# A change to a kernel

A Trainium2 kernel in Tile for eight cores. Each change is traced through the code before it is run; then its result is given, and at the end why.

## The inputs

From the reference program:

~~~python
D_MODEL = 2048
BATCH = 1
SEQ = 1024
DEPTH = 1
DEC_BATCH = 1
DEC_SEQ = 256
PAST_LEN = 128
GRID_W = 64
NA_HEADS = 8
NA_HEAD_DIM = 128
NA_WIDTH = NA_HEADS * NA_HEAD_DIM
NA_WIN_ROWS = 8
NA_WIN_COLS = 16
ML_HEADS = 4
ML_HEAD_DIM = 256
ML_WIDTH = ML_HEADS * ML_HEAD_DIM
ML_CHUNK = 64
ML_CONV_W = 5
MIX_WIDTH = NA_WIDTH + ML_WIDTH
N_GATE_COLS = 2 * 2 * ML_HEADS
PROJ_COLS = 4 * NA_WIDTH + 5 * ML_WIDTH + N_GATE_COLS
RMS_EPS = 1e-6
kernel_name = 'hymba_na2d_mlstm_bidir_encoder'
_drawn_inputs = setup_float32
def setup_float32(seed: int = 0) -> dict:
    key = jax.random.key(0)
    ks = jax.random.split(key, 12)
    nrm = jax.random.normal
    x_prompt = nrm(ks[0], (BATCH, SEQ, D_MODEL), jnp.float32)
    x_sample = nrm(ks[1], (DEC_BATCH, DEC_SEQ, D_MODEL), jnp.float32)
    ln_w = 1.0 + 0.02 * nrm(ks[2], (DEPTH, D_MODEL), jnp.float32)
    w_in = nrm(ks[3], (DEPTH, D_MODEL, PROJ_COLS), jnp.float32) * (D_MODEL ** -0.5)
    na_rpb = 0.1 * nrm(ks[4], (DEPTH, NA_HEADS, 2 * NA_WIN_ROWS - 1, 2 * NA_WIN_COLS - 1), jnp.float32)
    ml_conv_w = nrm(ks[5], (DEPTH, ML_CONV_W, 2 * ML_WIDTH), jnp.float32) * (ML_CONV_W ** -0.5)
    ml_conv_b = 0.02 * nrm(ks[6], (DEPTH, 2 * ML_WIDTH), jnp.float32)
    ig_b = 0.1 * nrm(ks[7], (DEPTH, 2, 1, ML_HEADS), jnp.float32)
    fg_b = jnp.linspace(3.0, 6.0, ML_HEADS, dtype=jnp.float32)[None, None, None, :] + 0.1 * nrm(ks[8], (DEPTH, 2, 1, ML_HEADS), jnp.float32)
    ml_gate_b = jnp.concatenate([ig_b, fg_b], axis=2)
    ml_norm_w = 1.0 + 0.02 * nrm(ks[9], (DEPTH, ML_WIDTH), jnp.float32)
    w_out = nrm(ks[10], (DEPTH, MIX_WIDTH, D_MODEL), jnp.float32) * (MIX_WIDTH ** -0.5)
    final_norm_w = 1.0 + 0.02 * nrm(ks[11], (D_MODEL,), jnp.float32)
    return {'x_prompt': x_prompt, 'x_sample': x_sample, 'ln_w': ln_w, 'w_in': w_in, 'na_rpb': na_rpb,
            'ml_conv_w': ml_conv_w, 'ml_conv_b': ml_conv_b, 'ml_gate_b': ml_gate_b, 'ml_norm_w': ml_norm_w,
            'w_out': w_out, 'final_norm_w': final_norm_w}
def setup_float32(seed=0):
    import zlib
    import numpy as np
    out = dict(_drawn_inputs(seed))
    spreads = {}
    factors = {'ln_w': 6.038, 'na_rpb': 7.48, 'ml_conv_b': 8.0, 'ml_norm_w': 8.0, 'final_norm_w': 2.903}
    for name, (base, spread) in spreads.items():
        noise = np.random.default_rng([zlib.crc32(name.encode()), seed]).standard_normal(out[name].shape)
        drawn = base * np.exp(spread * noise) if base else spread * noise
        out[name] = __import__('jax').numpy.asarray(drawn.astype(out[name].dtype))
    for name, factor in factors.items():
        out[name] = (out[name] * factor).astype(out[name].dtype)
    return out
def setup_inputs():
    return {k: jnp.asarray(v).astype(jnp.bfloat16) for k, v in setup_float32(0).items()}
~~~

## The kernel

This version passes the check below. Parts that the changes do not touch are left out, as marked.

~~~python
import math
import concourse.tile as tile
import concourse.bass as bass
from concourse import mybir
from concourse.kernels.custom_comms import collective as ccol
from concourse.masks import make_identity
A = mybir.AluOpType
F = mybir.ActivationFunctionType
AX = mybir.AxisListType
bf = mybir.dt.bfloat16
f32 = mybir.dt.float32
G8 = [list(range(8))]
PAIRS = [[0, 1], [2, 3], [4, 5], [6, 7]]
LN64 = math.log(64.0)
NEG = -1.0e30
TT = 1280
NCH = [(0, 512), (512, 512), (1024, 256)]
def input_shard_spec():
    return {
        "na_rpb": (None, ("core_a", "core_b", "hbm"), None, None),
        "ml_gate_b": (None, None, None, ("core_a", "core_b")),
        "ml_norm_w": (None, ("core_a", "core_b", "hbm")),
    }
# ... lines 24 to 29 stand in the diff
    pidv = V.partition_id()
    w_in = ins["w_in"][0].rearrange("(k p) c -> p k c", p=128)
    w_out = ins["w_out"][0].rearrange("(k p) c -> p k c", p=128)
    d_rs = nc.dram_tensor("d_rs", [TT], f32)
    d_g2 = nc.dram_tensor("d_g2", [2, TT], f32)
    d_rpb = nc.dram_tensor("d_rpb", [15, 128], bf)
    d_ai = [nc.dram_tensor(f"d_ai{i}", [128, TT], bf) for i in range(2)]
    d_ao = [nc.dram_tensor(f"d_ao{i}", [256, TT], bf) for i in range(2)]
    with tc.sbuf_pool(name="sb", bufs=1) as sb, tc.psum_pool(name="pj", bufs=8) as pj, \
            tc.manual_schedule(engines={mybir.EngineType.PE, mybir.EngineType.SP}):
        def tl(shape, dt, name, tag=None, bufs=None):
            kw = {}
            if tag is not None:
                kw["tag"] = tag
            if bufs is not None:
                kw["bufs"] = bufs
            return sb.tile(shape, dt, name=name, **kw)
        def ps_tile(name):
            return pj.tile([128, 512], f32, name=name, tag="pj")
        def tp_tile(name):
            return pj.tile([128, 512], f32, name=name, tag="pj")[:].bitcast(bf)
        xT = tl([128, 16, TT], bf, "xT", tag="xT", bufs=1)
        w1 = tl([128, 16, 384], bf, "w1", tag="w1", bufs=1)
        w3a = tl([128, 16, 272], bf, "w3a", tag="w3", bufs=1)
        w2 = tl([128, 16, 256], bf, "w2", tag="w2", bufs=1)
# ... lines 55 to 57 left out
        with nc.allow_non_contiguous_dma(reason="small"):
            S.dma_start(out=lnb[:], in_=ins["ln_w"][0].rearrange("(k p) -> p k", p=128))
        V.tensor_copy(out=lnw[:], in_=lnb[:])
# ... lines 61 to 76 left out
        Q.dma_start(out=w3a[:, :, 128:256], in_=w_in[:, :, bass.ds(pid * 128 + 6144, 128)])
        with nc.allow_non_contiguous_dma(reason="gate columns"):
            Q.dma_start(out=w3a[:, :, 256:272], in_=w_in[:, :, 9216:9232])
        Q.dma_start(out=w3a[:, :, 0:128], in_=w_in[:, :, bass.ds(pid * 128 + 2048, 128)])
        idb = tl([128, 128], bf, "idb")
        make_identity(nc, idb[:])
        idf = tl([128, 128], f32, "idf")
# ... lines 84 to 86 left out
        nln = tl([128, 1], f32, "nln")
# ... lines 88 to 90 left out
        P.memset(ss[:], 1.0)
        S.activation(sqt[:, 0:2048], xo[:, 0, :], F.Square, accum_out=ss[:, 0:1])
        S.activation(sqt[0:32, 0:2048], xo[0:32, 1, :], F.Square, accum_out=ss[0:32, 1:2])
        V.tensor_scalar(out=ss[:], in0=ss[:], scalar1=1.0 / 2048, scalar2=1e-6, op0=A.mult, op1=A.add)
        P.tensor_tensor(out=ss[:], in0=ss[:], in1=nhalf[:, 0:2], op=A.pow)
        rg = tl([128, 8, 2], f32, "rg")
        with tc.collective(replica_groups=G8, shared_outs=[rg[:]], sems=1) as cc:
# ... lines 98 to 113 stand in the diff
        rp = tl([15, 128], bf, "rp")
        P.memset(rp[:], 0.0)
        with nc.allow_non_contiguous_dma(reason="small"):
            for i in range(2):
                Q.dma_start(out=cwb[:, i, 0:5], in_=ins["ml_conv_w"][0].rearrange("j f -> f j")[bass.ds(pid * 128 + i * 1024, 128), :])
                Q.dma_start(out=cwb[:, i, 5:6], in_=ins["ml_conv_b"].rearrange("o f -> f o")[bass.ds(pid * 128 + i * 1024, 128), :])
            Q.dma_start(out=gbb[:], in_=ins["ml_gate_b"][:].rearrange("o a b c -> (o a b c)").partition_broadcast(128))
            Q.dma_start(out=mnb[:], in_=ins["ml_norm_w"][:].rearrange("o f -> f o"))
            Q.dma_start(out=rp[:, 48:79], in_=ins["na_rpb"][0, 0])
        Q.dma_start(out=d_rpb[:], in_=rp[:])
        cw = tl([128, 2, 6], f32, "cw")
        V.tensor_copy(out=cw[:], in_=cwb[:])
        mnw = tl([128, 1], f32, "mnw")
        V.tensor_copy(out=mnw[:], in_=mnb[:])
        for i, base in enumerate((1024, 3072)):
            Q.dma_start(out=w2[:, :, i * 128:(i + 1) * 128], in_=w_in[:, :, bass.ds(pid * 128 + base, 128)])
        mrt = tl([128, 1282], f32, "mrt", tag="t5", bufs=2)
        mr = mrt[:, 0:512].bitcast(bf).rearrange("p (s c) -> p s c", c=64)
        P.memset(mr, 0.0)
        toe = bass.AP(d_rpb[:].tensor, 0, [[1, 64], [128, 15], [1, 64]])
# ... lines 134 to 139 stand in the diff
            for k in range(16):
                for i in range(3):
                    for n in range(n0, n1):
                        o, l = NCH[n]
# ... lines 144 to 151 stand in the diff
        for i in range(2):
            for n, (o, l) in enumerate(NCH):
                po = o + (2 if n < 2 else 4)
                if n == 1:
                    V.tensor_copy(out=raw[:, i, o:o + l], in_=p1[i][n])
                else:
# ... lines 158 to 167 stand in the diff
        for b in range(10):
            p3 = ps_tile(f"p3_{b}")
            for k in range(16):
                T.matmul(p3[:, 0:272], lhsT=xT[:, k, b * 128:(b + 1) * 128], rhs=w3a[:, k, :], start=(k == 0), stop=(k == 15))
            S.activation(vv[:, b, 0:256], p3[:, 0:256], F.Copy, scale=rs[:, b:b + 1])
            S.activation(gt[:, b, :], p3[:, 256:272], F.Copy, scale=rs[:, b:b + 1])
        w3b = tl([128, 16, 384], bf, "w3b", tag="w1", bufs=1)
        for i, base in enumerate((7168, 8192)):
# ... lines 176 to 181 left out
        qk = tl([128, 4, TT], bf, "qk", tag="qk", bufs=1)
        for i in range(2):
            S.activation(acc[:, i, :], rwn[:, i, 0:1282], F.Identity, bias=cw[:, i, 5:6], scale=cw[:, i, 0:1])
            for j in range(1, 5):
                V.scalar_tensor_tensor(out=acc[:, i, :], in0=rwn[:, i, j:j + 1282], scalar=cw[:, i, j:j + 1], in1=acc[:, i, :],
                                       op0=A.mult, op1=A.add)
            th = tl([128, 1282], f32, f"th{i}", tag="t5", bufs=2)
            S.activation(th[:], acc[:, i, :], F.Tanh, scale=0.5)
            V.scalar_tensor_tensor(out=ag[:, i, 0:1024], in0=th[:, 0:1024], scalar=1.0, in1=acc[:, i, 0:1024], op0=A.add, op1=A.mult)
# ... lines 191 to 197 stand in the diff
            for k in range(16):
                T.matmul(p2[:, 0:l], lhsT=w2[:, k, 0:128], rhs=xT[:, k, o:o + l], start=(k == 0), stop=(k == 15))
            V.tensor_tensor(out=nq[:, 1, o:o + l], in0=p2[:, 0:l], in1=rsb[:, o:o + l], op=A.mult)
        sgt = tl([128, TT], bf, "sgt")
        def s4(n):
            o, l = NCH[n]
            p4 = ps_tile(f"p4_{n}")
            for k in range(16):
                T.matmul(p4[:, 0:l], lhsT=w2[:, k, 128:256], rhs=xT[:, k, o:o + l], start=(k == 0), stop=(k == 15))
            gx = tl([128, 1282], f32, f"gx{n}", tag="t5", bufs=2)
# ... lines 208 to 317 stand in the diff
        for i in range(2):
            pf = ps_tile(f"pf{i}")
            T.matmul(pf[:], lhsT=flip[:], rhs=mr[:, i * 8:(i + 1) * 8, :].rearrange("p s c -> p (s c)"), start=True, stop=True)
            V.tensor_copy(out=mb[:, i * 8:(i + 1) * 8, :].rearrange("p s c -> p (s c)"), in_=pf[:])
        for h in range(2):
            m = mb[h * 64:(h + 1) * 64]
            P.affine_select(out=m[:, :, 0:48], in_=m[:, :, 0:48], pattern=[[0, 16], [1, 48]], compare_op=A.is_ge, fill=NEG,
                            base=8, channel_multiplier=-1)
            P.affine_select(out=m[:, :, 16:64], in_=m[:, :, 16:64], pattern=[[0, 16], [-1, 48]], compare_op=A.is_ge, fill=NEG,
                            base=7 - 16, channel_multiplier=1)
        mi = tl([128, 9, 64], bf, "mi")
# ... lines 329 to 340 stand in the diff
            for k in range(16):
                T.matmul(p5[:, 0:256], lhsT=xT[:, k, b * 128:(b + 1) * 128], rhs=w3b[:, k, 0:256], start=(k == 0), stop=(k == 15))
            tz = tl([128, 1282], f32, f"tz{b}", tag="t5", bufs=2)
            S.activation(tz[:, 0:256], p5[:, 0:256], F.Tanh, scale=rs2[:, b:b + 1])
            V.scalar_tensor_tensor(out=tz[:, 128:256], in0=tz[:, 128:256], scalar=1.0, in1=p5[:, 128:256], op0=A.add, op1=A.mult)
            V.scalar_tensor_tensor(out=oz[:, b, :], in0=tz[:, 0:128], scalar=1.0, in1=tz[:, 128:256], op0=A.add, op1=A.mult)
        call = tl([128, 2, 10, 2, 129], bf, "call", tag="call", bufs=1)
        def score(c):
            sl = slice(c * 128, (c + 1) * 128)
            pS = ps_tile(f"pS{c}")
            for r in range(2):
                T.matmul(pS[:, 0:128], lhsT=qkv[:, 1, r, sl], rhs=qkv[:, 0, r, sl], start=(r == 0), stop=(r == 1))
            V.tensor_tensor(out=wt[:, :, sl], in0=pS[:, 0:128].unsqueeze(1).to_broadcast([128, 2, 128]), in1=wt[:, :, sl], op=A.mult)
# ... lines 354 to 356 left out
        def kwk(i):
            d, c, nx, st = steps[i]
            sl = slice(c * 128, (c + 1) * 128)
            pK = tp_tile(f"pK{i}")
            for r in range(2):
                T.transpose(pK[:, r * 128:(r + 1) * 128], qkv[:, 1, r, sl], idb[:])
            kw = tl([128, 256], bf, f"kw{i}", tag="kw", bufs=4)
            if d == 0:
                V.tensor_scalar(out=kw[:], in0=pK[:, 0:256], scalar1=ka[:, d, c:c + 1], scalar2=None, op0=A.mult)
            else:
                S.activation(kw[:], pK[:, 0:256], F.Copy, scale=ka[:, d, c:c + 1])
            kws[i] = kw
        def upd(i):
            d, c, nx, st = steps[i]
            kw = kws.pop(i)
            pU = ps_tile(f"pU{i}")
            for r in range(2):
                T.matmul(pU[:, r * 129:(r + 1) * 129], lhsT=kw[:, r * 128:(r + 1) * 128], rhs=vv[:, c, 128:257], start=True, stop=True)
            cf = tl([128, 258], f32, f"cf{i}", tag=f"cf{d}", bufs=2)
            if st == 0:
                V.tensor_copy(out=cf[:], in_=pU[:, 0:258])
# ... lines 378 to 384 stand in the diff
        def outc(c):
            sl = slice(c * 128, (c + 1) * 128)
            pN = ps_tile(f"pN{c}")
            for d in range(2):
                o = pN[:, d * 129:(d + 1) * 129]
# ... lines 390 to 403 left out
        atA = tl([128, 8, 96], bf, "atA")
        atB = tl([128, 8, 64], bf, "atB")
# ... lines 406 to 414 left out
        def na1(t):
            k0, nk, a = na_keys(t)
            sx = tl([128, 640], f32, f"sx{t}", tag="sx", bufs=2)
            st2 = tl([128, 4], f32, f"st{t}", tag="st", bufs=3)
            halves = [(0, nk)] if nk <= 512 else [(0, 320), (320, 256)]
            for (o, l) in halves:
                pq = ps_tile(f"pq{t}_{o}")
                T.matmul(pq[:, 0:l], lhsT=nq[:, 0, t * 128:(t + 1) * 128], rhs=nq[:, 1, k0 + o:k0 + o + l], start=True, stop=True)
                bias = mi[:, o // 64:(o + l) // 64, :] if a is None else mb[:, a + o // 64:a + (o + l) // 64, :]
# ... lines 424 to 432 left out
        def na2(t):
            k0, nk, a = na_keys(t)
            pr = prs.pop(t)
            nb = (nk + 127) // 128
            ptp = tp_tile(f"ptp{t}")
            pt = tl([128, 5, 128], bf, f"pt{t}", tag="pt", bufs=2)
            for j in range(nb):
                kk = min(128, nk - j * 128)
                T.transpose(ptp[0:kk, j * 128:(j + 1) * 128], pr[:, j * 128:j * 128 + kk], idb[:])
            nf = nk // 128
            S.activation(pt[:, 0:nf, :].rearrange("p j q -> p (j q)"), ptp[:, 0:nf * 128], F.Copy)
            if nb > nf:
                V.tensor_copy(out=pt[0:64, nf, :], in_=ptp[0:64, nf * 128:nb * 128])
            pts[t] = pt
        def na3(t):
            k0, nk, a = na_keys(t)
            pt = pts.pop(t)
            nb = (nk + 127) // 128
            pa = ps_tile(f"pa{t}")
            for j in range(nb):
                kk = min(128, nk - j * 128)
                T.matmul(pa[:, 0:128], lhsT=vv[0:kk, k0 // 128 + j, 0:128], rhs=pt[0:kk, j, :], start=(j == 0), stop=(j == nb - 1))
            sg = sgt[:, t * 128:(t + 1) * 128]
            if t < 4:
                dst, w = atA[:, 2 * t:2 * t + 2, 0:64], 64
            elif t < 8:
                dst, w = atB[:, 2 * t - 8:2 * t - 6, :], 64
            else:
                dst, w = atA[:, 4 * (t - 8):4 * (t - 8) + 4, 64:96], 32
# ... lines 462 to 527 stand in the diff
            if kt < 8:
# ... lines 529 to 535 stand in the diff
            w = 32 if h == 2 else 64
            nj = 128 // w
            if h not in pOs:
                pOs[h] = [ps_tile(f"pO{h}_{i}") for i in range(nn)]
            for kt in kts:
                for i in range(nn):
                    for j in range(nj):
                        T.matmul(pOs[h][i][j * w:(j + 1) * w, :], lhsT=lhs(kt, h), rhs=wcol(kt, j * nn * 512 + i * 512, 512),
                                 start=(kt == 0), stop=(kt == 15))
        gi = [0]
        def gath(name):
# ... lines 547 to 553 stand in the diff
                t = tl([128, 4352], bf, name, tag="w3", bufs=1)[:, 0:4096]
# ... lines 555 to 560 stand in the diff
            n = cc.remote_dma_broadcast_einops(hg[:], hss[:], remote_sem=s0, repeat="R p b -> S p R b")
            cc.wait_inc(s0, n, acquire=[hg[:]])
        hr = tl([128, 10], f32, "hr")
        V.tensor_reduce(out=hr[:], in_=hg[:, bass.ds((pidv // 2) * 2, 2), :].rearrange("p r b -> p b r"), axis=AX.X, op=A.add)
# ... lines 565 to 576 stand in the diff
            if b < 4:
                dst, w = mem[:, 2 * b:2 * b + 2, 0:64], 64
            elif b < 8:
                dst, w = mem[:, 2 * b - 8:2 * b - 6, 64:128], 64
# ... lines 581 to 591 stand in the diff
            nn = 1 if h == 2 else 2
            yo = h * 1024
            pO = pOs[h]
            sy = tl([128, 4], f32, f"sy{h}", tag="sy", bufs=3)
            sys_[h] = sy
# ... lines 597 to 600 left out
        def finish(h):
# ... lines 602 to 612 left out
            for i in range(nn):
# ... lines 614 to 617 left out
                with tc.collective(replica_groups=G8, shared_outs=[go], sems=1) as cc:
                    (s0,) = cc.sems
                    n = cc.remote_dma_broadcast_einops(go, yn[:, a:a + 512], remote_sem=s0, repeat="R p f -> S p R f")
                    cc.wait_inc(s0, n, acquire=[go])
                for j in range(nj):
                    c0 = j * width + i * 512
                    if h == 2:
                        dst = outs[1][0, :, c0:c0 + 512].rearrange("(R t) f -> t R f", t=32)
                    else:
                        dst = outs[0][0, h * 512:(h + 1) * 512, c0:c0 + 512].rearrange("(R t) f -> t R f", t=64)
# ... lines 628 to 637 left out
~~~

## The check

Each version is built for the chip and then run in the instruction-level simulator with its race detector on. The run must end, and the outputs must be finite and agree with the reference within bounds. A version can fail by a data race, a semaphore race, a deadlock, NaN or inf, wrong values, a read of memory that it has not written, or a refusal by the build. The simulator fills memory that was never written with NaN and refuses most reads of bytes that still belong to an earlier tile. Tile gives a tile its slot at its first write; tiles of one tag take their slots in the order in which the code first writes them, while other ready work may be reordered; a deadlock over slots is found when the kernel is built.

## Change 1, to the kernel above

~~~diff
--- before.py
+++ after.py
@@ -24,6 +24,7 @@
 def kernel(tc, ins, outs):
     nc = tc.nc
     xp, xs = ins["x_prompt"], ins["x_sample"]
+    hp = tc.high_priority
     V, S, P, Q, T = nc.vector, nc.scalar, nc.gpsimd, nc.sync, nc.tensor
     pid = Q.partition_id()
     pida = S.partition_id()
@@ -98,16 +99,6 @@
             (s0,) = cc.sems
             n = cc.remote_dma_broadcast_einops(rg[:], ss[:], remote_sem=s0, repeat="R p b -> S p R b")
             cc.wait_inc(s0, n, acquire=[rg[:]])
-        rsb = tl([128, TT], f32, "rsb")
-        rs = tl([128, 10], f32, "rs")
-        with nc.allow_non_contiguous_dma(reason="small"):
-            for h in range(2):
-                P.dma_start(out=d_rs[h * 512:(h + 1) * 512].rearrange("(r t) -> t r", t=64), in_=rg[h * 64:(h + 1) * 64, :, 0])
-            P.dma_start(out=d_rs[1024:1280].rearrange("(r t) -> t r", t=32), in_=rg[0:32, :, 1])
-            P.dma_start(out=rsb[:], in_=d_rs[:].partition_broadcast(128))
-            P.dma_start(out=rs[:], in_=d_rs[:].rearrange("(b p) -> p b", p=128))
-        rs2 = tl([128, 10], f32, "rs2")
-        V.tensor_scalar(out=rs2[:], in0=rs[:], scalar1=0.5, scalar2=None, op0=A.mult)
         cwb = tl([128, 2, 6], bf, "cwb")
         gbb = tl([128, 4], bf, "gbb")
         mnb = tl([128, 1], bf, "mnb")
@@ -134,6 +125,16 @@
         with nc.allow_non_contiguous_dma(reason="toeplitz"):
             Q.dma_start(out=mr[0:64, 0:15, :], in_=toe)
             Q.dma_start(out=mr[64:128, 1:16, :], in_=toe)
+        rsb = tl([128, TT], f32, "rsb")
+        rs = tl([128, 10], f32, "rs")
+        with nc.allow_non_contiguous_dma(reason="small"):
+            for h in range(2):
+                Q.dma_start(out=d_rs[h * 512:(h + 1) * 512].rearrange("(r t) -> t r", t=64), in_=rg[h * 64:(h + 1) * 64, :, 0])
+            Q.dma_start(out=d_rs[1024:1280].rearrange("(r t) -> t r", t=32), in_=rg[0:32, :, 1])
+            Q.dma_start(out=rsb[:], in_=d_rs[:].partition_broadcast(128))
+            Q.dma_start(out=rs[:], in_=d_rs[:].rearrange("(b p) -> p b", p=128))
+        rs2 = tl([128, 10], f32, "rs2")
+        V.tensor_scalar(out=rs2[:], in0=rs[:], scalar1=0.5, scalar2=None, op0=A.mult)
         bk = [ps_tile(f"p1_{i}") for i in range(8)]
         p1 = [[bk[2 * i][:, :], bk[2 * i + 1][:, :], bk[6 + i // 2][:, (i % 2) * 256:(i % 2) * 256 + 256]] for i in range(3)]
         for (n0, n1) in ((0, 2), (2, 3)):
@@ -144,8 +145,8 @@
                         T.matmul(p1[i][n][:, 0:l], lhsT=w1[:, k, i * 128:(i + 1) * 128], rhs=xT[:, k, o:o + l],
                                  start=(k == 0 and not (i == 1 and n == 2)), stop=(k == 15), skip_group_check=(i < 2 and n == 2))
         raw = tl([128, 3, 1286], bf, "raw", tag="call", bufs=1)
-        nq = tl([128, 2, 1286], bf, "nq", tag="r5", bufs=2)
-        rwn = tl([128, 2, 1286], bf, "rwn", tag="r5", bufs=2)
+        nq = tl([128, 2, TT], bf, "nq")
+        rwn = tl([128, 2, 1286], bf, "rwn", tag="rw", bufs=1)
         P.memset(rwn[:, :, 0:2], 0.0)
         P.memset(rwn[:, :, 1026:1028], 0.0)
         P.memset(rwn[:, :, 1284:1286], 0.0)
@@ -158,10 +159,7 @@
                     S.activation(raw[:, i, o:o + l], p1[i][n], F.Copy)
                 V.tensor_tensor(out=rwn[:, i, po:po + l], in0=raw[:, i, o:o + l], in1=rsb[:, o:o + l], op=A.mult)
         for n, (o, l) in enumerate(NCH):
-            if n == 1:
-                V.tensor_copy(out=raw[:, 2, o:o + l], in_=p1[2][n])
-            else:
-                S.activation(raw[:, 2, o:o + l], p1[2][n], F.Copy)
+            V.scalar_tensor_tensor(out=nq[:, 0, o:o + l], in0=p1[2][n], scalar=128.0 ** -0.5, in1=rsb[:, o:o + l], op0=A.mult, op1=A.mult)
         vv = tl([128, 10, 258], bf, "vv")
         P.memset(vv[:, :, 256:257], 1.0)
         gt = tl([128, 10, 16], f32, "gt")
@@ -191,7 +189,6 @@
             V.scalar_tensor_tensor(out=ag[:, i, 1024:1280], in0=th[:, 1026:1282], scalar=1.0, in1=acc[:, i, 1026:1282], op0=A.add, op1=A.mult)
             Q.dma_start(out=d_ai[i][:], in_=ag[:, i, :])
             ccol(tc, "AllGather", A.bypass, PAIRS, ins=[d_ai[i][:]], outs=[d_ao[i][:]])
-        V.scalar_tensor_tensor(out=nq[:, 0, 0:TT], in0=raw[:, 2, 0:TT], scalar=128.0 ** -0.5, in1=rsb[:], op0=A.mult, op1=A.mult)
         def nak(n):
             o, l = NCH[n]
             p2 = ps_tile(f"p2_{n}")
@@ -208,110 +205,8 @@
             V.tensor_tensor(out=gx[:, 0:l], in0=p4[:, 0:l], in1=rsb[:, o:o + l], op=A.mult)
             S.activation(gx[:, 512:512 + l], gx[:, 0:l], F.Tanh, scale=0.5)
             V.scalar_tensor_tensor(out=sgt[:, o:o + l], in0=gx[:, 512:512 + l], scalar=1.0, in1=gx[:, 0:l], op0=A.add, op1=A.mult)
-        gs = tl([128, 10, 4], f32, "gs")
-        V.tensor_copy(out=gs[:].unsqueeze(3), in_=gt[:].rearrange("p b (j m) -> p b j m", m=4)[:, :, :, bass.ds(pidv // 2, 1)])
-        V.tensor_tensor(out=gs[:], in0=gs[:], in1=gbb[:].unsqueeze(1).to_broadcast([128, 10, 4]), op=A.add)
-        gv = gs[:].rearrange("p b (d t) -> p t d b", t=2)
-        fx = tl([128, 2, 10], f32, "fx")
-        fm = tl([128, 2, 10], f32, "fm")
-        lf = tl([128, 2, 10], f32, "lf")
-        V.tensor_copy(out=fx[:], in_=gv[:, 1])
-        V.tensor_scalar(out=fm[:], in0=fx[:], scalar1=0.0, scalar2=None, op0=A.min)
-        V.scalar_tensor_tensor(out=fx[:], in0=fm[:], scalar=2.0, in1=fx[:], op0=A.mult, op1=A.subtract)
-        S.activation(fx[:], fx[:], F.Exp)
-        S.activation(fx[:], fx[:], F.Ln, bias=1.0)
-        V.tensor_tensor(out=lf[:], in0=fm[:], in1=fx[:], op=A.subtract)
-        tri = tl([128, 3, 128], f32, "tri", tag="tri", bufs=1)
-        P.memset(tri[:], 1.0)
-        P.affine_select(out=tri[:, 0, :], in_=tri[:, 0, :], pattern=[[1, 128]], compare_op=A.is_ge, fill=0.0, base=0, channel_multiplier=-1)
-        P.affine_select(out=tri[:, 1, :], in_=tri[:, 1, :], pattern=[[-1, 128]], compare_op=A.is_ge, fill=0.0, base=0, channel_multiplier=1)
-        nak(0)
-        nak(1)
-        pg = ps_tile("pg")
-        for d in range(2):
-            T.matmul(pg[:, d * 10:(d + 1) * 10], lhsT=tri[:, d, :], rhs=lf[:, d, :], start=True, stop=True)
-        T.matmul(pg[:, 20:40], lhsT=tri[:, 2, :], rhs=lf[:].rearrange("p d b -> p (d b)"), start=True, stop=True)
-        zr = tl([128, 1], f32, "zr")
-        P.memset(zr[:], 0.0)
-        fa = tl([128, 2, 2, 10], f32, "fa")
-        V.tensor_copy(out=fa[:].rearrange("p k d b -> p (k d b)"), in_=pg[:, 0:40])
-        pre = tl([128, 2, 10], f32, "pre")
-        P.memset(pre[:], 0.0)
-        tot = fa[:, 1]
-        V.tensor_tensor_scan(out=pre[:, 0, 1:8], data0=tot[:, 0, 0:7], data1=zr[:].to_broadcast([128, 7]), initial=0.0, op0=A.add, op1=A.add)
-        V.tensor_tensor_scan(out=pre[:, 1, 0:7][:, ::-1], data0=tot[:, 1, 1:8][:, ::-1], data1=zr[:].to_broadcast([128, 7]), initial=0.0,
-                             op0=A.add, op1=A.add)
-        V.tensor_copy(out=pre[:, 0, 9:10], in_=tot[:, 0, 8:9])
-        V.tensor_copy(out=pre[:, 1, 8:9], in_=tot[:, 1, 9:10])
-        fc = tl([128, 2, 10], f32, "fc")
-        V.tensor_tensor(out=fc[:], in0=fa[:, 0], in1=pre[:], op=A.add)
-        ut = tl([128, 2, 32], f32, "ut")
-        P.memset(ut[:], 0.0)
-        V.tensor_tensor(out=ut[:, :, 0:10], in0=gv[:, 0], in1=fc[:], op=A.subtract)
-        u = ut[:, :, 0:10]
-        nak(2)
-        pu = ps_tile("pu")
-        T.transpose(pu[0:64, 0:128], ut[:].rearrange("p d b -> p (d b)"), idf[:])
-        mx = tl([64, 128], f32, "mx")
-        P.memset(mx[:], 0.0)
-        V.tensor_tensor_scan(out=mx[0:10, :], data0=pu[0:10, 0:128], data1=zr[0:10, :].to_broadcast([10, 128]), initial=0.0, op0=A.max, op1=A.max)
-        V.tensor_tensor_scan(out=mx[32:42, :][:, ::-1], data0=pu[32:42, 0:128][:, ::-1], data1=zr[32:42, :].to_broadcast([10, 128]), initial=0.0,
-                             op0=A.max, op1=A.max)
-        V.tensor_scalar(out=mx[:], in0=mx[:], scalar1=-1.0, scalar2=None, op0=A.mult)
-        for d in range(2):
-            Q.dma_start(out=d_g2[d].rearrange("(b t) -> b t", t=128), in_=mx[32 * d:32 * d + 10, :])
-        nm = tl([128, 2, TT], f32, "nm", tag="big", bufs=1)
-        Q.dma_start(out=nm[:], in_=d_g2[:].partition_broadcast(128))
-        for i in range(2):
-            Q.dma_start(out=qk[:, i:4:2, :], in_=d_ao[i][:].rearrange("(a p) f -> p a f", p=128))
-        woc = tl([128, 4352], bf, "woc", tag="w3", bufs=1)
-        for k in range(2):
-            Q.dma_start(out=woc[:, k * 2048:(k + 1) * 2048], in_=w_out[:, 6 + k, :])
-        s4(0)
-        pum = ps_tile("pum")
-        T.transpose(pum[:, 0:64], mx[:], idf[0:64, 0:64])
-        nmv = nm[:].rearrange("p d (b t) -> p d b t", t=128)
-        rr = tl([128, 2, 10], f32, "rr")
-        rn = tl([128, 2, 10], f32, "rn")
-        P.memset(rr[:], 0.0)
-        V.tensor_copy(out=rn[:, 0, :], in_=nmv[:, 0, :, 127])
-        V.tensor_copy(out=rn[:, 1, :], in_=nmv[:, 1, :, 0])
-        V.tensor_tensor_scan(out=rr[:, 0, 1:8], data0=rn[:, 0, 0:7], data1=zr[:].to_broadcast([128, 7]), initial=0.0, op0=A.min, op1=A.min)
-        V.tensor_tensor_scan(out=rr[:, 1, 0:7][:, ::-1], data0=rn[:, 1, 1:8][:, ::-1], data1=zr[:].to_broadcast([128, 7]), initial=0.0,
-                             op0=A.min, op1=A.min)
-        V.tensor_copy(out=rr[:, 0, 9:10], in_=rn[:, 0, 8:9])
-        V.tensor_copy(out=rr[:, 1, 8:9], in_=rn[:, 1, 9:10])
-        V.tensor_tensor(out=rn[:], in0=rn[:], in1=rr[:], op=A.min)
-        gdec = tl([128, 2, 10], f32, "gdec")
-        V.tensor_tensor(out=gdec[:], in0=rn[:], in1=rr[:], op=A.subtract)
-        S.activation(gdec[:], gdec[:], F.Exp)
-        ka = tl([128, 2, 10], f32, "ka")
-        V.tensor_tensor(out=ka[:], in0=u, in1=rn[:], op=A.add)
-        S.activation(ka[:], ka[:], F.Exp)
-        en = tl([128, 2, 10], f32, "en")
-        V.tensor_tensor(out=en[:], in0=pum[:, 0:64].rearrange("p (d b) -> p d b", d=2)[:, :, 0:10], in1=rr[:], op=A.min)
-        V.tensor_tensor(out=en[:], in0=en[:], in1=fc[:], op=A.subtract)
-        S.activation(en[:], en[:], F.Exp)
-        rb = tl([128, 2, 10], f32, "rb")
-        V.tensor_scalar(out=rb[:], in0=rr[:], scalar1=-1.0, scalar2=None, op0=A.mult)
-        qs = [tl([128, 2, TT], bf, f"qs{d}", tag=f"qs{d}", bufs=1) for d in range(2)]
-        qkv = qk[:].rearrange("p (r a) t -> p a r t", a=2)
-        wt = tl([128, 2, TT], bf, "wt", tag="wt", bufs=1)
-        for d in range(2):
-            ex = tl([128, 1282], f32, f"ex{d}", tag="t5", bufs=2)
-            for c in range(10):
-                V.tensor_scalar(out=ex[:, c * 128:(c + 1) * 128], in0=nmv[:, d, c, :], scalar1=rb[:, d, c:c + 1], scalar2=0.0, op0=A.add, op1=A.min)
-            e = tl([128, TT], bf, f"e{d}", tag="sx", bufs=2)
-            S.activation(e[:], ex[:, 0:TT], F.Exp, bias=nln[:, 0:1])
-            for c in range(10):
-                V.tensor_scalar(out=nmv[:, d, c, :], in0=nmv[:, d, c, :], scalar1=rr[:, d, c:c + 1], scalar2=u[:, d, c:c + 1], op0=A.min, op1=A.add)
-            sg = 1 if d == 0 else -1
-            P.affine_select(out=nmv[:, d], in_=nmv[:, d], pattern=[[0, 10], [sg, 128]], compare_op=A.is_ge, fill=NEG, base=0,
-                            channel_multiplier=-sg)
-            S.activation(wt[:, d, :], nm[:, d, :], F.Exp, bias=nln[:, 0:1])
-            V.tensor_tensor(out=qs[d][:], in0=qkv[:, 0], in1=e[:].unsqueeze(1).to_broadcast([128, 2, TT]), op=A.mult)
         mb = tl([128, 16, 64], bf, "mb")
-        flip = tl([128, 128], bf, "flip")
+        flip = tl([128, 128], bf, "flip", tag="mt", bufs=2)
         P.memset(flip[:], 0.0)
         for i in (63, 191):
             P.affine_select(out=flip[:], in_=flip[:], pattern=[[1, 128]], compare_op=A.not_equal, fill=1.0, base=-i, channel_multiplier=1)
@@ -329,12 +224,6 @@
         P.tensor_copy(out=mi[:], in_=mb[:, 3:12, :])
         P.memset(mi[0:64, 8:9, :], NEG)
         P.memset(mi[64:128, 0:1, :], NEG)
-        s4(1)
-        s4(2)
-        wod = tl([128, 16, 256], bf, "wod", tag="w2", bufs=1)
-        wodv = wod[:].rearrange("p a b -> p (a b)")
-        for k in range(2):
-            Q.dma_start(out=wodv[:, k * 2048:(k + 1) * 2048], in_=w_out[:, 8 + k, :])
         oz = tl([128, 10, 128], bf, "oz")
         def ozb(b):
             p5 = ps_tile(f"p5_{b}")
@@ -378,7 +267,7 @@
             else:
                 V.scalar_tensor_tensor(out=cf[:], in0=cfs[d][:], scalar=gdec[:, d, c:c + 1], in1=pU[:, 0:258], op0=A.mult, op1=A.add)
             cfs[d] = cf
-            P.tensor_copy(out=call[:, d, nx].rearrange("p r e -> p (r e)"), in_=cf[:])
+            S.activation(call[:, d, nx].rearrange("p r e -> p (r e)"), cf[:], F.Copy)
         hsb = tl([128, 10, 128], f32, "hsb", tag="ag", bufs=1)
         hss = tl([128, 10], f32, "hss")
         firsts = [(0, 8), (7, 9)]
@@ -462,66 +351,30 @@
             V.tensor_tensor(out=dst, in0=pa[:, 0:128].rearrange("p (s q) -> p s q", q=w), in1=sg.rearrange("p (s q) -> p s q", q=w), op=A.mult)
         nat = [8, 9, 0, 1, 2, 3, 4, 5, 6, 7]
         oord = [3, 4, 2, 5, 1, 6, 0, 7, 8, 9]
-        for i in range(12):
-            if i < 10:
-                ozb(i)
-                na1(nat[i])
-            if 1 <= i < 11:
-                na2(nat[i - 1])
-            if 2 <= i < 12:
-                na3(nat[i - 2])
-            if 2 <= i < 7:
-                score(2 * i - 4)
-                score(2 * i - 3)
-            if 3 <= i < 11:
-                kwk(2 * i - 6)
-                kwk(2 * i - 5)
-            if 4 <= i < 12:
-                upd(2 * i - 8)
-                upd(2 * i - 7)
-            if 8 <= i < 12:
-                outc(oord[2 * (i - 8)])
-                outc(oord[2 * (i - 8) + 1])
-        outc(8)
-        outc(9)
-        gall = tl([128, 2, 1286], bf, "gall", tag="r5", bufs=2)
-        gfl = gall[:].rearrange("p a b -> p (a b)")
-        gA = gfl[:, 0:768].rearrange("p (s f) -> p s f", s=8)
-        gB = gfl[:, 768:1280].rearrange("p (s f) -> p s f", s=8)
-        gM = gfl[:, 1280:2560].rearrange("p (s f) -> p s f", s=8)
-        for (dst, src) in ((gA, atA), (gB, atB)):
-            with tc.collective(replica_groups=G8, shared_outs=[dst], sems=1) as cc:
-                (s0,) = cc.sems
-                n = cc.remote_dma_broadcast_einops(dst, src[:], remote_sem=s0, rearrange="R p S f -> S p R f")
-                cc.wait_inc(s0, n, acquire=[dst])
-        wob = tl([128, 16, TT], bf, "wob", tag="xT", bufs=1)
-        wobf = wob[:].rearrange("p k t -> p (k t)")
-        for k in range(6):
-            Q.dma_start(out=wobf[:, k * 2048:(k + 1) * 2048], in_=w_out[:, 10 + k, :])
-        xy = tl([128, 4 * TT], bf, "xy", tag="qk", bufs=1)
-        xr, yn = xy[:, 0:2560], xy[:, 2560:5120]
-        fw = tl([128, 2 * TT], bf, "fw", tag="wt", bufs=1)
-        fnw = ins["final_norm_w"]
-        for j in range(2):
-            for h in range(2):
-                Q.dma_start(out=xr[j * 64:(j + 1) * 64, h * 1024:(h + 1) * 1024], in_=xp[0, bass.ds(pid * 64 + h * 512, 64), j * 1024:(j + 1) * 1024])
-            Q.dma_start(out=fw[j * 64:(j + 1) * 64, 0:1024], in_=fnw[j * 1024:(j + 1) * 1024].partition_broadcast(64))
-        for j in range(4):
-            Q.dma_start(out=xr[j * 32:(j + 1) * 32, 2048:2560], in_=xs[0, bass.ds(pid * 32, 32), j * 512:(j + 1) * 512])
-            Q.dma_start(out=fw[j * 32:(j + 1) * 32, 1024:1536], in_=fnw[j * 512:(j + 1) * 512].partition_broadcast(32))
-        selx = tl([128, 3, 128], f32, "selx", tag="tri", bufs=1)
-        sel2, sel4 = selx[:, 0, :], selx[:, 1, :]
-        for s_, w in ((sel2, 64), (sel4, 32)):
-            P.memset(s_, 0.0)
-            for i in range(-(128 // w) + 1, 128 // w):
-                P.affine_select(out=s_, in_=s_, pattern=[[-1, 128]], compare_op=A.not_equal, fill=1.0, base=i * w, channel_multiplier=1)
-        ysq = tl([128, 1282], f32, "ysq", tag="t5", bufs=2)
+        GX = {}
+        def exchange_att():
+            gall = tl([128, 2, 1286], bf, "gall", tag="rw", bufs=1)
+            gfl = gall[:].rearrange("p a b -> p (a b)")
+            GX["gA"] = gfl[:, 0:768].rearrange("p (s f) -> p s f", s=8)
+            GX["gB"] = gfl[:, 768:1280].rearrange("p (s f) -> p s f", s=8)
+            GX["gM"] = gfl[:, 1280:2560].rearrange("p (s f) -> p s f", s=8)
+            for (dst, src) in ((GX["gA"], atA), (GX["gB"], atB)):
+                with tc.collective(replica_groups=G8, shared_outs=[dst], sems=1) as cc:
+                    (s0,) = cc.sems
+                    n = cc.remote_dma_broadcast_einops(dst, src[:], remote_sem=s0, rearrange="R p S f -> S p R f")
+                    cc.wait_inc(s0, n, acquire=[dst])
+        W = {}
+        def load_wob():
+            wob = tl([128, 16, TT], bf, "wob", tag="xT", bufs=1)
+            W["b"] = wob[:].rearrange("p k t -> p (k t)")
+            for k in range(6):
+                Q.dma_start(out=W["b"][:, k * 2048:(k + 1) * 2048], in_=w_out[:, 10 + k, :])
         def lhs(kt, h):
             if h == 0:
-                return (gA[:, kt, 0:64] if kt < 8 else gM[:, kt - 8, 0:64])
+                return (GX["gA"][:, kt, 0:64] if kt < 8 else GX["gM"][:, kt - 8, 0:64])
             if h == 1:
-                return (gB[:, kt, 0:64] if kt < 8 else gM[:, kt - 8, 64:128])
-            return (gA[:, kt, 64:96] if kt < 8 else gM[:, kt - 8, 128:160])
+                return (GX["gB"][:, kt, 0:64] if kt < 8 else GX["gM"][:, kt - 8, 64:128])
+            return (GX["gA"][:, kt, 64:96] if kt < 8 else GX["gM"][:, kt - 8, 128:160])
         def wcol(kt, o, l):
             if kt < 6:
                 return woa[:, kt, o:o + l]
@@ -529,7 +382,7 @@
                 return woc[:, (kt - 6) * 2048 + o:(kt - 6) * 2048 + o + l]
             if kt < 10:
                 return wodv[:, (kt - 8) * 2048 + o:(kt - 8) * 2048 + o + l]
-            return wobf[:, (kt - 10) * 2048 + o:(kt - 10) * 2048 + o + l]
+            return W["b"][:, (kt - 10) * 2048 + o:(kt - 10) * 2048 + o + l]
         pOs = {}
         def proj(h, kts):
             nn = 1 if h == 2 else 2
@@ -547,7 +400,7 @@
             g = gi[0]
             gi[0] += 1
             if g < 2:
-                t = wobf[:, 12288 + g * 4096:12288 + (g + 1) * 4096]
+                t = W["b"][:, 12288 + g * 4096:12288 + (g + 1) * 4096]
             elif g == 2:
                 t = tl([128, 6144], bf, name, tag="w1", bufs=1)[:, 0:4096]
             elif g == 3:
@@ -555,6 +408,184 @@
             else:
                 t = tl([128, 4096], bf, name, tag="w2", bufs=1)[:, 0:4096]
             return t.rearrange("p (r f) -> p r f", r=8)
+        nak(0)
+        nak(1)
+        with hp():
+            gs = tl([128, 10, 4], f32, "gs")
+            V.tensor_copy(out=gs[:].unsqueeze(3), in_=gt[:].rearrange("p b (j m) -> p b j m", m=4)[:, :, :, bass.ds(pidv // 2, 1)])
+            V.tensor_tensor(out=gs[:], in0=gs[:], in1=gbb[:].unsqueeze(1).to_broadcast([128, 10, 4]), op=A.add)
+            gv = gs[:].rearrange("p b (d t) -> p t d b", t=2)
+            fx = tl([128, 2, 10], f32, "fx")
+            fm = tl([128, 2, 10], f32, "fm")
+            lf = tl([128, 2, 10], f32, "lf")
+            V.tensor_copy(out=fx[:], in_=gv[:, 1])
+            V.tensor_scalar(out=fm[:], in0=fx[:], scalar1=0.0, scalar2=None, op0=A.min)
+            V.scalar_tensor_tensor(out=fx[:], in0=fm[:], scalar=2.0, in1=fx[:], op0=A.mult, op1=A.subtract)
+            S.activation(fx[:], fx[:], F.Exp)
+            S.activation(fx[:], fx[:], F.Ln, bias=1.0)
+            V.tensor_tensor(out=lf[:], in0=fm[:], in1=fx[:], op=A.subtract)
+            tri = tl([128, 3, 128], f32, "tri", tag="tri", bufs=1)
+            P.memset(tri[:], 1.0)
+            P.affine_select(out=tri[:, 0, :], in_=tri[:, 0, :], pattern=[[1, 128]], compare_op=A.is_ge, fill=0.0, base=0, channel_multiplier=-1)
+            P.affine_select(out=tri[:, 1, :], in_=tri[:, 1, :], pattern=[[-1, 128]], compare_op=A.is_ge, fill=0.0, base=0, channel_multiplier=1)
+            pg = ps_tile("pg")
+            for d in range(2):
+                T.matmul(pg[:, d * 10:(d + 1) * 10], lhsT=tri[:, d, :], rhs=lf[:, d, :], start=True, stop=True)
+            T.matmul(pg[:, 20:40], lhsT=tri[:, 2, :], rhs=lf[:].rearrange("p d b -> p (d b)"), start=True, stop=True)
+            zr = tl([128, 1], f32, "zr")
+            P.memset(zr[:], 0.0)
+            fa = tl([128, 2, 2, 10], f32, "fa")
+            V.tensor_copy(out=fa[:].rearrange("p k d b -> p (k d b)"), in_=pg[:, 0:40])
+            pre = tl([128, 2, 10], f32, "pre")
+            P.memset(pre[:], 0.0)
+            tot = fa[:, 1]
+            V.tensor_tensor_scan(out=pre[:, 0, 1:8], data0=tot[:, 0, 0:7], data1=zr[:].to_broadcast([128, 7]), initial=0.0, op0=A.add, op1=A.add)
+            V.tensor_tensor_scan(out=pre[:, 1, 0:7][:, ::-1], data0=tot[:, 1, 1:8][:, ::-1], data1=zr[:].to_broadcast([128, 7]), initial=0.0,
+                                 op0=A.add, op1=A.add)
+            V.tensor_copy(out=pre[:, 0, 9:10], in_=tot[:, 0, 8:9])
+            V.tensor_copy(out=pre[:, 1, 8:9], in_=tot[:, 1, 9:10])
+            fc = tl([128, 2, 10], f32, "fc")
+            V.tensor_tensor(out=fc[:], in0=fa[:, 0], in1=pre[:], op=A.add)
+            ut = tl([128, 2, 32], f32, "ut")
+            P.memset(ut[:], 0.0)
+            V.tensor_tensor(out=ut[:, :, 0:10], in0=gv[:, 0], in1=fc[:], op=A.subtract)
+            u = ut[:, :, 0:10]
+        nak(2)
+        with hp():
+            pu = ps_tile("pu")
+            T.transpose(pu[0:64, 0:128], ut[:].rearrange("p d b -> p (d b)"), idf[:])
+            mx = tl([64, 128], f32, "mx")
+            P.memset(mx[:], 0.0)
+            V.tensor_tensor_scan(out=mx[0:10, :], data0=pu[0:10, 0:128], data1=zr[0:10, :].to_broadcast([10, 128]), initial=0.0, op0=A.max, op1=A.max)
+            V.tensor_tensor_scan(out=mx[32:42, :][:, ::-1], data0=pu[32:42, 0:128][:, ::-1], data1=zr[32:42, :].to_broadcast([10, 128]), initial=0.0,
+                                 op0=A.max, op1=A.max)
+        na1(8)
+        na1(9)
+        with hp():
+            bcol = tl([64, 1], f32, "bcol")
+            V.tensor_copy(out=bcol[0:32, :], in_=mx[0:32, 127:128])
+            V.tensor_copy(out=bcol[32:64, :], in_=mx[32:64, 0:1])
+            pb = ps_tile("pb")
+            T.transpose(pb[0:1, 0:64], bcol[:], idf[0:64, 0:64])
+            crow = tl([1, 64], f32, "crow")
+            P.memset(crow[:], 0.0)
+            V.tensor_tensor_scan(out=crow[:, 1:8], data0=pb[0:1, 0:7], data1=zr[0:1, :].to_broadcast([1, 7]), initial=0.0, op0=A.max, op1=A.max)
+            V.tensor_tensor_scan(out=crow[:, 32:39][:, ::-1], data0=pb[0:1, 33:40][:, ::-1], data1=zr[0:1, :].to_broadcast([1, 7]), initial=0.0,
+                                 op0=A.max, op1=A.max)
+            V.tensor_copy(out=crow[:, 9:10], in_=pb[0:1, 8:9])
+            V.tensor_copy(out=crow[:, 40:41], in_=pb[0:1, 41:42])
+        s4(2)
+        with hp():
+            pc = ps_tile("pc")
+            T.transpose(pc[0:64, 0:1], crow[:], idf[0:1, 0:1])
+            ccol_ = tl([64, 1], f32, "ccol_")
+            V.tensor_copy(out=ccol_[:], in_=pc[0:64, 0:1])
+            V.tensor_scalar(out=mx[:], in0=mx[:], scalar1=ccol_[:, 0:1], scalar2=-1.0, op0=A.max, op1=A.mult)
+            for d in range(2):
+                Q.dma_start(out=d_g2[d].rearrange("(b t) -> b t", t=128), in_=mx[32 * d:32 * d + 10, :])
+            nm = tl([128, 2, TT], f32, "nm", tag="big", bufs=1)
+            Q.dma_start(out=nm[:], in_=d_g2[:].partition_broadcast(128))
+        for i in range(2):
+            Q.dma_start(out=qk[:, i:4:2, :], in_=d_ao[i][:].rearrange("(a p) f -> p a f", p=128))
+        woc = tl([128, 4352], bf, "woc", tag="w3", bufs=1)
+        for k in range(2):
+            Q.dma_start(out=woc[:, k * 2048:(k + 1) * 2048], in_=w_out[:, 6 + k, :])
+        na2(8)
+        na1(0)
+        na2(9)
+        na3(8)
+        s4(0)
+        with hp():
+            pum = ps_tile("pum")
+            T.transpose(pum[:, 0:64], mx[:], idf[0:64, 0:64])
+            nmv = nm[:].rearrange("p d (b t) -> p d b t", t=128)
+            en = tl([128, 2, 10], f32, "en")
+            V.tensor_tensor(out=en[:], in0=pum[:, 0:64].rearrange("p (d b) -> p d b", d=2)[:, :, 0:10], in1=fc[:], op=A.subtract)
+            S.activation(en[:], en[:], F.Exp)
+            rr = tl([128, 2, 10], f32, "rr")
+            rn = tl([128, 2, 10], f32, "rn")
+            P.memset(rr[:], 0.0)
+            V.tensor_copy(out=rn[:, 0, :], in_=nmv[:, 0, :, 127])
+            V.tensor_copy(out=rn[:, 1, :], in_=nmv[:, 1, :, 0])
+            V.tensor_copy(out=rr[:, 0, 1:8], in_=rn[:, 0, 0:7])
+            V.tensor_copy(out=rr[:, 0, 9:10], in_=rn[:, 0, 8:9])
+            V.tensor_copy(out=rr[:, 1, 0:7], in_=rn[:, 1, 1:8])
+            V.tensor_copy(out=rr[:, 1, 8:9], in_=rn[:, 1, 9:10])
+            gdec = tl([128, 2, 10], f32, "gdec")
+            V.tensor_tensor(out=gdec[:], in0=rn[:], in1=rr[:], op=A.subtract)
+            S.activation(gdec[:], gdec[:], F.Exp)
+            ka = tl([128, 2, 10], f32, "ka")
+            V.tensor_tensor(out=ka[:], in0=u, in1=rn[:], op=A.add)
+            S.activation(ka[:], ka[:], F.Exp)
+            rb = tl([128, 2, 10], f32, "rb")
+            V.tensor_scalar(out=rb[:], in0=rr[:], scalar1=-1.0, scalar2=-LN64, op0=A.mult, op1=A.add)
+            ub = tl([128, 2, 10], f32, "ub")
+            V.tensor_scalar(out=ub[:], in0=u, scalar1=-LN64, scalar2=None, op0=A.add)
+            qs = [tl([128, 2, TT], bf, f"qs{d}", tag=f"qs{d}", bufs=1) for d in range(2)]
+            qkv = qk[:].rearrange("p (r a) t -> p a r t", a=2)
+            wt = tl([128, 2, TT], bf, "wt", tag="wt", bufs=1)
+            e = tl([128, 2, 1286], bf, "e", tag="rw", bufs=1)
+            for d in range(2):
+                sg = 1 if d == 0 else -1
+                for c in range(10):
+                    S.activation(e[:, d, c * 128:(c + 1) * 128], nmv[:, d, c, :], F.Exp, bias=rb[:, d, c:c + 1])
+                P.affine_select(out=nmv[:, d], in_=nmv[:, d], pattern=[[0, 10], [sg, 128]], compare_op=A.is_ge, fill=NEG, base=0,
+                                channel_multiplier=-sg)
+                for c in range(10):
+                    S.activation(wt[:, d, c * 128:(c + 1) * 128], nmv[:, d, c, :], F.Exp, bias=ub[:, d, c:c + 1])
+                V.tensor_tensor(out=qs[d][:], in0=qkv[:, 0], in1=e[:, d, 0:TT].unsqueeze(1).to_broadcast([128, 2, TT]), op=A.mult)
+        na1(1)
+        na2(0)
+        na3(9)
+        s4(1)
+        wod = tl([128, 16, 256], bf, "wod", tag="w2", bufs=1)
+        wodv = wod[:].rearrange("p a b -> p (a b)")
+        for k in range(2):
+            Q.dma_start(out=wodv[:, k * 2048:(k + 1) * 2048], in_=w_out[:, 8 + k, :])
+        na1(2)
+        na2(1)
+        na3(0)
+        nat = [3, 4, 5, 6, 7]
+        for i in range(12):
+            if i < 10:
+                ozb(i)
+            if i < 5:
+                na1(nat[i])
+            if i < 6:
+                na2(2 if i == 0 else nat[i - 1])
+            if i < 7:
+                na3(i + 1)
+            if 2 <= i < 7:
+                score(2 * i - 4)
+                score(2 * i - 3)
+            if 2 <= i < 10:
+                kwk(2 * i - 4)
+                kwk(2 * i - 3)
+            if 3 <= i < 11:
+                upd(2 * i - 6)
+                upd(2 * i - 5)
+            if i == 7:
+                exchange_att()
+            if i == 10:
+                load_wob()
+                proj(0, range(8))
+            if i == 11:
+                proj(2, range(8))
+            if 7 <= i < 12:
+                outc(oord[2 * (i - 7)])
+                outc(oord[2 * (i - 7) + 1])
+        xy = tl([128, 4 * TT], bf, "xy", tag="qk", bufs=1)
+        xr, yn = xy[:, 0:2560], xy[:, 2560:5120]
+        fw = tl([128, 2 * TT], bf, "fw", tag="wt", bufs=1)
+        fnw = ins["final_norm_w"]
+        for j in range(2):
+            for h in range(2):
+                Q.dma_start(out=xr[j * 64:(j + 1) * 64, h * 1024:(h + 1) * 1024], in_=xp[0, bass.ds(pid * 64 + h * 512, 64), j * 1024:(j + 1) * 1024])
+            Q.dma_start(out=fw[j * 64:(j + 1) * 64, 0:1024], in_=fnw[j * 1024:(j + 1) * 1024].partition_broadcast(64))
+        for j in range(4):
+            Q.dma_start(out=xr[j * 32:(j + 1) * 32, 2048:2560], in_=xs[0, bass.ds(pid * 32, 32), j * 512:(j + 1) * 512])
+            Q.dma_start(out=fw[j * 32:(j + 1) * 32, 1024:1536], in_=fnw[j * 512:(j + 1) * 512].partition_broadcast(32))
+        proj(1, range(8))
         hg = tl([128, 8, 10], f32, "hg")
         with tc.collective(replica_groups=G8, shared_outs=[hg[:]], sems=1) as cc:
             (s0,) = cc.sems
@@ -565,12 +596,10 @@
         V.tensor_scalar(out=hr[:], in0=hr[:], scalar1=1.0 / 256, scalar2=1e-6, op0=A.mult, op1=A.add)
         P.tensor_tensor(out=hr[:], in0=hr[:], in1=nhalf[:, 0:10], op=A.pow)
         V.scalar_tensor_tensor(out=hr[:], in0=hr[:], scalar=0.25, in1=rs[:], op0=A.mult, op1=A.mult)
-        for h in (0, 2, 1):
-            proj(h, range(8))
         memb = tl([128, 2564], f32, "memb", tag="big", bufs=1)
         mem = memb[:, 0:640].bitcast(bf).rearrange("p (s f) -> p s f", s=8)
         for b in range(10):
-            mt = tl([128, 128], bf, f"mt{b}", tag="mt", bufs=3)
+            mt = tl([128, 128], bf, f"mt{b}", tag="mt", bufs=2)
             V.scalar_tensor_tensor(out=mt[:], in0=hsb[:, b, :], scalar=hr[:, b:b + 1], in1=oz[:, b, :], op0=A.mult, op1=A.mult)
             pm = tp_tile(f"pm{b}")
             T.transpose(pm[:, 0:128], mt[:], idb[:])
@@ -581,11 +610,18 @@
             else:
                 dst, w = mem[:, 4 * (b - 8):4 * (b - 8) + 4, 128:160], 32
             S.activation(dst, pm[:, 0:128].rearrange("p (s q) -> p s q", q=w), F.Copy, scale=mnw[:, 0:1])
-        with tc.collective(replica_groups=G8, shared_outs=[gM], sems=1) as cc:
+        with tc.collective(replica_groups=G8, shared_outs=[GX["gM"]], sems=1) as cc:
             (s0,) = cc.sems
-            n = cc.remote_dma_broadcast_einops(gM, mem, remote_sem=s0, rearrange="R p S f -> S p R f")
-            cc.wait_inc(s0, n, acquire=[gM])
+            n = cc.remote_dma_broadcast_einops(GX["gM"], mem, remote_sem=s0, rearrange="R p S f -> S p R f")
+            cc.wait_inc(s0, n, acquire=[GX["gM"]])
         y = tl([128, 2564], f32, "y", tag="big", bufs=1)
+        selx = tl([128, 3, 128], f32, "selx", tag="tri", bufs=1)
+        sel2, sel4 = selx[:, 0, :], selx[:, 1, :]
+        for s_, w in ((sel2, 64), (sel4, 32)):
+            P.memset(s_, 0.0)
+            for i in range(-(128 // w) + 1, 128 // w):
+                P.affine_select(out=s_, in_=s_, pattern=[[-1, 128]], compare_op=A.not_equal, fill=1.0, base=i * w, channel_multiplier=1)
+        ysq = tl([128, 1282], f32, "ysq", tag="t5", bufs=2)
         WID = {0: 64, 1: 64, 2: 32}
         sys_ = {}
         def resid(h):
~~~

### Trace

1. Hunks in order.
- `hp = tc.high_priority` is a new name.
- The `d_rs`/`rsb`/`rs`/`rs2` block moves below the Toeplitz loads, and its DMAs go from `P` to `Q`.
- `nq` gets its own tag and width TT. `rwn` moves to tag `rw`, one slot.
- `nq[:, 0]` is written straight from `p1[2][n]`.
- The gate block moves below the function definitions and takes the carried maximum through `bcol`, `pb`, `crow`, `pc`, `ccol_`.
- `flip` joins tag `mt` (2 slots, was 3 for `mt`). The `call` copy moves to ScalarE.
- `gall` goes to `rw`, inside `exchange_att`. `wob` goes inside `load_wob`.
- Attention tiles, `s4`, the main loop and `proj` are interleaved anew. `selx` and `ysq` move later.

2. Is `rs` late for any reader? The first readers are `rwn` (`in1=rsb`), the new `nq[:, 0]` write and the `p3` copies, all below the moved block. SP follows written order. `rg` is filled by an earlier collective, and the three `d_rs` writes cover 0:512, 512:1024 and 1024:1280 before both loads. The Trainium skill's DMA page says one queue does not order a read after a write, so a semaphore must. Tile makes that dependency, as for `Q.dma_start(out=d_rpb[:]...)` followed by `in_=toe`. The transfers are f32 to f32, with no cast, so a DMA issued from SP is legal.

3. Could the eight `p1` banks jam? All eight slots are held and `p3_0` needs one. The `p1[2][n]` evacuations need `rsb`, whose SP DMAs precede the `w3b` load, and the collective behind `rg` needs no PE result from here. `p1[2][2]` is `bk[7][:, 0:256]`, matching the 256-wide write. Each new instruction has one PSUM input and one SBUF input. `raw[:, 2]` has no printed reader left.

4. Width of `nq`: `na1` reads row 0 up to 9·128+128 = 1280, and row 1 at `k0 + o + l`. `na_keys` is left out. Row 1 was written only at 0:1280 before too, so a longer read would already have met unwritten bytes. No printed line indexes past TT.

5. Carried maximum by hand. After the two scans, `mx` row b holds the running maximum of its block, rows 32..41 reversed, the rest zero. `bcol` takes column 127 for rows 0..31 and column 0 for 32..63. `pb[0:1, 0:64]` is `bcol.T`: K=64, M=1, identity 64×64.
- `crow[0]` = 0, `crow[1]` = pb0, `crow[7]` = max(pb0..pb6). `crow[8]` = 0, `crow[9]` = pb8.
- Reversed: `crow[38]` = pb39, `crow[32]` = max(pb33..pb39), `crow[39]` = 0, `crow[40]` = pb41, `crow[41]` = 0.

Every unset entry is covered by `P.memset(crow[:], 0.0)`. `pc[0:64, 0:1]` has K=1, M=64, with a 1×1 identity. The scalar `ccol_` starts in the same quadrant as `mx`. `mx` becomes minus the full running maximum.

6. Do the formulas still agree? The old code had `rn = min(rn, rr)`; the new `nm` already contains the carry, so column 127 (or 0) is the inclusive value, and `rr` is its shift by one within blocks 0..7 and 8..9. `en` drops the `min` because `pum` contains it. Old `e` was exp(min(nm−rr, 0)−ln64); now nm ≤ rr always, and `rb` = −rr−LN64. Old `wt` used min(nm, rr)+u with bias `nln`; now the exponent is nm + `ub`, `ub` = u−LN64, with NEG put in first. The line setting `nln` is left out; the definition of `LN64` and the name agree with −ln64. `e[:, d]` is read from `nmv` before `affine_select` overwrites it in written order, which Tile keeps.

7. Slots of `rw`: `rwn`, then `e`, then `gall`. `rwn` ends with the convolution reads. `e` ends with the two `qs` products. `exchange_att` comes at i=7, with no earlier `rw` tile depending on it. `e` has shape [128, 2, 1286] and only 0:1280 of each row is written and read.

8. Tag `t5`, two slots: `sqt`, `mrt`, th0, th1, gx2, gx0, gx1, tz0... `mrt` is held until the `pf` matmuls, which now precede `nak(0)` and every `s4` on PE. Whichever slot th1 gets, `pf` does not depend on it. Tag `mt`: `flip` ends at `pf1`, long before `mt0`.

9. Attention order: na1 8, 9; na2 8; na1 0; na2 9; na3 8; na1 1; na2 0; na3 9; na1 2; na2 1; na3 0. Loop i=0: na1(3), na2(2), na3(1). i=4: na1(7), na2(6), na3(5). i=5: na2(7), na3(6). i=6: na3(7). At most two `pr` and two `pt` are live, as before. `na3(8)` needs `sgt` 1024:1152, written by `s4(2)` above it; `na3(0)` follows `s4(0)`. `na1(8)` follows `nak(2)`; `mb` and `mi` precede all.

10. State loop: kwk(0,1) at i=2, (14,15) at i=9; upd(0,1) at i=3, (14,15) at i=10. Four `kw` are live at most, equal to `bufs=4`. `outc(3)` and `outc(4)` at i=7 come after upd step 9, the same lag as old i=8; the last pair at i=11 comes after upd 15. Scores finish at i=6.

11. Does `proj` at i=10 jam PSUM or SP? `atB` is finished by na3(7) at i=6, before `exchange_att`. `range(8)` uses `woa` and `woc` only, so `wob` is not needed yet. `load_wob` takes the `xT` slot after ozb(9) at i=9. The `pO` tiles hold 2, then 3, then 5 of 8 banks, leaving three for `outc` and `pm`; the old text also held five across the ten `pm`. `wod` takes `w2` after `s4(1)`, its last reader. `xy` and `fw` come after the last `outc`.

12. Names and space. `woc`, `wodv`, `qkv`, `gdec`, `en` and `wt` are closures bound before their first call. `sb` in 32-byte units: `r5` 10304 becomes 5120+5152 = 10272; `flip` plus `mt` 1024 becomes 512; `bcol`, `crow`, `ccol_`, `ub` add 32+256+32+96 = 416. The net is 128 bytes less. The ScalarE copy of 258 columns into `call` is SBUF to SBUF and legal.

13. Could `hp` reorder something unsafe? PE and SP are in the manual schedule; the other engines keep Tile's dependencies, and inside the blocks no multi-slot SBUF tag is first written. Its exact behaviour is not shown.

14. Weighing: no fault was found. The riskiest new access is the remote write into `gall` in the slot `e` left, closed by the last read `in1=e[:, d, 0:TT]...` three stages earlier and by `shared_outs=[dst]`. Residual doubt sits in the left-out lines and the wide reordering. The forecast is a pass.

Verdict before the run: it passes the check (chance of passing: 77 in 100).

### Result

The version passed the check.

## Why change 1 passed

A near version produced NaN or inf:

~~~text
concourse.bass_interp.WorkerFailure: Worker process crashed during simulation: 1 (exit code 1), 2 (exit code 1), 3 (exit code 1), 4 (exit code 1), 5 (exit code 1), 6 (exit code 1), 8 (exit code 1)
Worker 1 raised bass_rust.NonfiniteError: dt.float32@nm_1100_set:[[2560, 128], [1, 128]]_acted has 2340 nonfinite elements, 14.2822265625%
(The other workers' errors are in this exception's `raised`, and on stderr.)
~~~

From that version to this one (the hunks that bear on the fault; 4 others are left out):

~~~diff
--- before.py
+++ after.py
@@ -524,17 +525,14 @@
             qkv = qk[:].rearrange("p (r a) t -> p a r t", a=2)
             wt = tl([128, 2, TT], bf, "wt", tag="wt", bufs=1)
+            e = tl([128, 2, 1286], bf, "e", tag="rw", bufs=1)
             for d in range(2):
                 sg = 1 if d == 0 else -1
-                for (c0, c1) in ((0, 5), (5, 10)):
-                    for c in range(c0, c1):
-                        S.activation(wt[:, d, c * 128:(c + 1) * 128], nmv[:, d, c, :], F.Exp, bias=ub[:, d, c:c + 1])
-                    wv = wt[:, d, c0 * 128:c1 * 128].rearrange("p (b t) -> p b t", t=128)
-                    P.affine_select(out=wv, in_=wv, pattern=[[0, 5], [sg, 128]], compare_op=A.is_ge, fill=0.0, base=0,
-                                    channel_multiplier=-sg)
-            for d in range(2):
-                e = tl([128, TT], bf, f"e{d}", tag="sx", bufs=2)
                 for c in range(10):
-                    S.activation(e[:, c * 128:(c + 1) * 128], nmv[:, d, c, :], F.Exp, bias=rb[:, d, c:c + 1])
-                V.tensor_tensor(out=qs[d][:], in0=qkv[:, 0], in1=e[:].unsqueeze(1).to_broadcast([128, 2, TT]), op=A.mult)
+                    S.activation(e[:, d, c * 128:(c + 1) * 128], nmv[:, d, c, :], F.Exp, bias=rb[:, d, c:c + 1])
+                P.affine_select(out=nmv[:, d], in_=nmv[:, d], pattern=[[0, 10], [sg, 128]], compare_op=A.is_ge, fill=NEG, base=0,
+                                channel_multiplier=-sg)
+                for c in range(10):
+                    S.activation(wt[:, d, c * 128:(c + 1) * 128], nmv[:, d, c, :], F.Exp, bias=ub[:, d, c:c + 1])
+                V.tensor_tensor(out=qs[d][:], in0=qkv[:, 0], in1=e[:, d, 0:TT].unsqueeze(1).to_broadcast([128, 2, TT]), op=A.mult)
         na1(1)
         na2(0)
~~~

The riskiest place is the decay weight `wt`. Its exponent at column t and partition s is `nm` + `u` − LN64. Where s is allowed, `nm` is minus a running maximum that includes that `u`, so the exponent is at most −LN64. Where s is masked, that maximum does not include the entry's `u`, so nothing bounds the exponent. The old `op0=A.min` against `rr` did not bound it either, since it only carried the earlier blocks' maximum in; the old text was safe because its `affine_select` also stood before the Exp.

The passing version writes `fill=NEG` into `nmv[:, d]` with `affine_select` before `F.Exp` with `bias=ub`, so masked entries become exp of about −1e30. Their unmasked values have already been used, by the `e` loop above it.

The near version ran the same `F.Exp` on unmasked `nmv` and put `fill=0.0` into `wt` afterwards. Its message names a ScalarE result computed from `nm` with pattern `[[2560, 128], [1, 128]]`, one 128-column block, with 2340 of 16384 elements nonfinite. That is fewer than the 8128 masked elements of such a block.

The message does not say which Exp it was. The `e` Exp has exponent `nm` − `rr` − LN64 with `nm` ≤ `rr`, so it cannot overflow; the `wt` Exp is the one left. The rule comes from the code and the message: the simulator refuses the nonfinite result at the activation, before any later select can replace it. What a chip would do with the near version was not run.

The trace in hindsight. Step 6 comes nearest to the deciding point with "with NEG put in first", but it never says that the unmasked exponent can overflow. The risk is closed in passing rather than understood.

Step 11 is false in "leaving three for `outc` and `pm`". Two `pO` banks are held at i=10 and three at i=11, so `outc` has six and then five slots. Five are held only from `proj(1, range(8))`, after the last `outc`.

Step 14 is false in "three stages earlier". The last read of `e` stands before the loop and `exchange_att` runs at i=7, so trips 0 to 6, seven of them, lie between. It also ranks `gall` as riskiest, where the near run points to the mask.

Steps 4 and 6 rest partly on left-out lines (`na_keys`, `nln`), and step 13 on unseen `hp` behaviour. The pass settles these for the simulator only.

To carry over. When a change moves a mask across an exponential, bound the exponent on the masked entries too: a select after the Exp comes too late for a check on the Exp's own result.
